# A change to a kernel

A Trainium2 kernel in raw Bass. Each change is traced through the code before it is run; then its result is given, and at the end why.

## The inputs

From the reference program:

~~~python
D_MODEL = 1024
BATCH = 1
SEQ = 256
DEPTH = 2
HEAD_DIM = 64
SWEEP_BLOCK = 128
RMS_EPS = 1e-6
NEG_INF = -1e30
MLA_HEADS = 8
MLA_Q_RANK = 256
MLA_KV_RANK = 128
MLA_NOPE = 64
MLA_ROPE = 32
MLA_V = 64
ROPE_THETA = 10000.0
SWA_HEADS = 8
SWA_KV_HEADS = 2
SWA_WINDOW = 128
MOBA_HEADS = 8
MOBA_BLOCK = 256
MOBA_TOPK = 3
SB_HEADS = 8
REL_BUCKETS = 32
REL_MAX_DIST = 2048
REL_HEADS = 8
N_GROUPS = 4
EXPERTS_PER_GROUP = 8
N_EXPERTS = N_GROUPS * EXPERTS_PER_GROUP
EXPERT_TOPK = 2
D_EXPERT = 256
MOE_CHUNK = 128
N_EVEN = (DEPTH + 1) // 2
N_ODD = DEPTH // 2
SWA_Q_W = SWA_HEADS * HEAD_DIM
SWA_KV_W = SWA_KV_HEADS * HEAD_DIM
IN_EVEN = MLA_Q_RANK + MLA_KV_RANK + MLA_ROPE + SWA_Q_W + 2 * SWA_KV_W
SPLIT_EVEN = (MLA_Q_RANK, MLA_Q_RANK + MLA_KV_RANK, MLA_Q_RANK + MLA_KV_RANK + MLA_ROPE,
              MLA_Q_RANK + MLA_KV_RANK + MLA_ROPE + SWA_Q_W,
              MLA_Q_RANK + MLA_KV_RANK + MLA_ROPE + SWA_Q_W + SWA_KV_W)
_drawn_inputs = setup_inputs
def setup_inputs(seed: int = 0) -> dict:
    key = jax.random.key(seed)
    k = jax.random.split(key, 21)
    f32 = jnp.float32
    nrm = lambda kk, shape, fan_in: jax.random.normal(kk, shape, f32) * fan_in ** -0.5
    gain = lambda kk, shape: 1.0 + 0.05 * jax.random.normal(kk, shape, f32)
    return {
        "x": jax.random.normal(k[0], (BATCH, SEQ, D_MODEL), f32),
        "norm_mix": gain(k[1], (DEPTH, D_MODEL)),
        "norm_ffn": gain(k[2], (DEPTH, D_MODEL)),
        "norm_final": gain(k[3], (D_MODEL,)),
        "rel_bias_table": 0.3 * jax.random.normal(k[4], (REL_BUCKETS, REL_HEADS), f32),
        "w_in_even": nrm(k[5], (N_EVEN, D_MODEL, IN_EVEN), D_MODEL),
        "g_mla_q": gain(k[6], (N_EVEN, MLA_Q_RANK)),
        "g_mla_kv": gain(k[7], (N_EVEN, MLA_KV_RANK)),
        "w_mla_qb": nrm(k[8], (N_EVEN, MLA_Q_RANK, MLA_HEADS * (MLA_NOPE + MLA_ROPE)), MLA_Q_RANK),
        "w_mla_kvb": nrm(k[9], (N_EVEN, MLA_KV_RANK, MLA_HEADS * (MLA_NOPE + MLA_V)), MLA_KV_RANK),
        "swa_sinks": 0.5 * jax.random.normal(k[10], (N_EVEN, SWA_HEADS), f32),
        "w_out_even": nrm(k[11], (N_EVEN, MIX_EVEN, D_MODEL), MIX_EVEN),
        "w_in_odd": nrm(k[12], (N_ODD, D_MODEL, IN_ODD), D_MODEL),
        "w_out_odd": nrm(k[13], (N_ODD, MIX_ODD, D_MODEL), MIX_ODD),
        "moe_w_group": nrm(k[14], (DEPTH, D_MODEL, N_GROUPS), D_MODEL),
        "moe_b_group": 0.01 * jax.random.normal(k[15], (DEPTH, N_GROUPS), f32),
        "moe_w_router": nrm(k[16], (DEPTH, D_MODEL, N_EXPERTS), D_MODEL),
        "moe_b_router": 0.01 * jax.random.normal(k[17], (DEPTH, N_EXPERTS), f32),
        "moe_w_gate": nrm(k[18], (DEPTH, N_EXPERTS, D_MODEL, D_EXPERT), D_MODEL),
        "moe_w_up": nrm(k[19], (DEPTH, N_EXPERTS, D_MODEL, D_EXPERT), D_MODEL),
        "moe_w_down": nrm(k[20], (DEPTH, N_EXPERTS, D_EXPERT, D_MODEL), D_EXPERT),
    }
def setup_inputs(seed=0):
    import zlib
    import numpy as np
    out = dict(_drawn_inputs(seed))
    spreads = {}
    factors = {'moe_b_group': 8.0, 'moe_b_router': 2.816}
    for name, (base, spread) in spreads.items():
        noise = np.random.default_rng([zlib.crc32(name.encode()), seed]).standard_normal(out[name].shape)
        drawn = base * np.exp(spread * noise) if base else spread * noise
        out[name] = __import__('jax').numpy.asarray(drawn.astype(out[name].dtype))
    for name, factor in factors.items():
        out[name] = (out[name] * factor).astype(out[name].dtype)
    return out
~~~

## The kernel

This version passes the check below. Parts that the changes do not touch are left out, as marked.

~~~python
from contextlib import ExitStack
import numpy as np
import concourse.bass as bass
from concourse import mybir
F32 = mybir.dt.float32
I32 = mybir.dt.int32
ALU = mybir.AluOpType
ACT = mybir.ActivationFunctionType
AX = mybir.AxisListType
P = 128
T = 256
TT = T // P
D = 1024
KD = D // P
HALF = D // 2
HEADS = 8
HD = 64
DEPTH = 2
EPS = 1e-6
NEG = -1e30
MLA_QR, MLA_KVR, ROPE = 256, 128, 32
MLA_SCALE = float(HD + ROPE) ** -0.5
HEAD_SCALE = float(HD) ** -0.5
WINDOW = 128
BUCKETS, MAX_DIST = 32, 2048
GROUPS, PER_GROUP = 4, 8
EXPERTS = GROUPS * PER_GROUP
FE = 256
SLOTS = 32
LOT = P // SLOTS
LOTS = EXPERTS // LOT
ROUNDS = T // SLOTS
BUILDS = LOTS + 1
RING = 6
SLOT_COLS = KD * HALF
BLK = T + P
def shape_constants():
    p = np.arange(P)[:, None]
    q = np.arange(P)
    t = np.arange(T)
    parts = {}
    parts["ident"] = (p == q[None]).astype(np.float32)
    parts["earlier"] = (p < q[None]).astype(np.float32)
    parts["ones"] = np.ones((P, P), np.float32)
    parts["stack"] = (p % SLOTS == np.arange(SLOTS)[None]).astype(np.float32)
    parts["iota"] = np.broadcast_to(q.astype(np.float32), (P, P))
    parts["first4"] = np.broadcast_to(np.arange(GROUPS, 0, -1, dtype=np.float32), (P, GROUPS))
    parts["first32"] = np.broadcast_to(np.arange(EXPERTS, 0, -1, dtype=np.float32), (P, EXPERTS))
    parts["slot0"] = np.broadcast_to(SLOTS * np.arange(EXPERTS, dtype=np.float32), (P, EXPERTS))
    parts["limits"] = np.broadcast_to(SLOTS * np.arange(1, ROUNDS, dtype=np.float32), (P, ROUNDS - 1))
    freqs = (np.float32(10000.0) ** (-np.arange(0, ROPE, 2, dtype=np.float32) / np.float32(ROPE))).astype(np.float32)
    ang = np.arange(T, dtype=np.float32)[None, :] * freqs[:, None]
    cos, sin = np.cos(ang).astype(np.float32), np.sin(ang).astype(np.float32)
    one = np.ones((HD, T), np.float32)
    parts["qrope"] = np.concatenate([one, cos, cos, sin, -sin])
    parts["kcos"] = np.concatenate([one, cos, cos, cos, cos])
    parts["ksin"] = np.concatenate([one, -sin, sin, sin, -sin])
    k2, k1 = t[None, :], q[None, :]
    parts["causal"] = np.concatenate([np.where(k2 <= p + P, 0.0, NEG), np.where(k1 <= p, 0.0, NEG)], 1)
    parts["strict"] = np.concatenate([np.where(k2 < p + P, 0.0, NEG), np.where(k1 < p, 0.0, NEG)], 1)
    carry = np.ones((P, BLK))
    carry[:, [T - 1, BLK - 1]] = 0.0
    parts["carry"] = carry
    at, n = {}, 0
    for name, a in parts.items():
        at[name] = (n, n + a.shape[1])
        n += a.shape[1]
    return np.ascontiguousarray(np.concatenate([np.asarray(a, np.float32) for a in parts.values()], 1)), at
def distance_constants():
    dist = T - 1 - np.arange(BLK)
# ... lines 71 to 81 left out
PAR = {}
# ... lines 83 to 87 left out
PAR_COLS = _n
class Banks:
    def __init__(self, nc, ctx):
        self.t = [ctx.enter_context(nc.psum_tensor(f"bank{i}", [P, 512], F32)) for i in range(8)]
        self.full = [ctx.enter_context(nc.semaphore(f"bank{i}_full")) for i in range(8)]
        self.free = [ctx.enter_context(nc.semaphore(f"bank{i}_free")) for i in range(8)]
        self.uses = [0] * 8
        self.at = {}
    def plan(self, key, bank):
        self.at[key] = (bank, self.uses[bank])
        self.uses[bank] += 1
    def begin(self, pe, key):
        b, n = self.at[key]
        if n:
            pe.wait_ge(self.free[b], n)
        return self.t[b]
    def written(self, ins, key):
        ins.then_inc(self.full[self.at[key][0]], 1)
    def read(self, eng, key):
        b, n = self.at[key]
        eng.wait_ge(self.full[b], n + 1)
        return self.t[b]
    def taken(self, eng, key):
        b, n = self.at[key]
        eng.wait_ge(self.free[b], n + 1)
    def release(self, ins, key):
        ins.then_inc(self.free[self.at[key][0]], 1)
class Steps:
    def __init__(self, sem):
        self.sem, self.n = sem, 0
    def __call__(self, eng, ins):
        self.n += 1
        ins.then_inc(self.sem, 1)
        eng.wait_ge(self.sem, self.n)
def trunk(nc, x, stream, kvb, router_w, params, table, consts, onehot, masks, w_gate, w_up, w_down, out, at):
    ctx = ExitStack()
    with ctx:
        def sb(name, shape, dt=F32):
            return ctx.enter_context(nc.sbuf_tensor(name, shape, dt))
        sems = {}
        def sem(name):
            if name not in sems:
                sems[name] = ctx.enter_context(nc.semaphore(name))
            return sems[name]
        B = Banks(nc, ctx)
        bank = B.t
        bias_rows = nc.dram_tensor("bias_rows", [2, HEADS, P * (BLK + 1)], F32, kind="Internal").ap()
# ... lines 135 to 137 left out
        rw = sb("rw", [P, DEPTH, KD, GROUPS + EXPERTS])
# ... lines 139 to 144 left out
        uT = sb("uT", [P, KD, T])
# ... lines 146 to 158 left out
        st = sb("st", [P, 16])
        lg = sb("lg", [P, TT, GROUPS + EXPERTS])
        mem = sb("mem", [P, TT, EXPERTS])
# ... lines 162 to 168 left out
        def view(tile, a, shape):
            flat = tile[:, :, :].rearrange("p a b -> p (a b)")[:, a:a + int(np.prod(shape))]
            names = " ".join("abc"[:len(shape)])
            sizes = dict(zip("abc"[1:], shape[1:]))
            return flat.rearrange(f"p ({names}) -> p {names}", **sizes) if len(shape) > 1 else flat
# ... lines 174 to 180 left out
        wT = view(v2, 3 * TT * P, [T])
        xg = view(bias, 0, [KD, P])
        part = view(bias, D, [2, 512])
        ys = view(bias, 2 * D, [2, HALF])
        def c(name, rows_=slice(0, P)):
            return con[rows_, at[name][0]:at[name][1]]
        def pcol(name, k=None):
            a, b = PAR[name]
            return par[:, a:b] if k is None else par[:, a + k:a + k + 1]
        ident, ones = c("ident"), c("ones")
        def win(s):
            return ring[:, s, :].rearrange("p (k n) -> p k n", k=KD)
        B.plan("rows", 7)
        upto = []
        for l in range(DEPTH):
            for b in range(4):
                B.plan(("uT", l, "mix", b), b)
            if l == 0:
                for i, b in enumerate((4, 5, 6, 7)):
                    B.plan(("low", i), b)
                for i in range(2):
                    B.plan(("swq", i), i)
                B.plan("swk", 2)
                B.plan("ssq", 4)
                B.plan("swv", 3)
                for i in range(4):
                    B.plan(("mq", i), (0, 1, 5, 6)[i])
                for i in range(4):
                    B.plan(("mk", i), (7, 2, 3, 4)[i])
                for i in range(TT):
                    B.plan(("mv", i), i)
            else:
                for i in range(12):
                    B.plan(("in1", i), (4 + i) % 8)
            for n in range(2 * HEADS):
                B.plan(("s", l, n), n % 3)
                B.plan(("t", l, n), 3 + n % 2)
                if n % 2 == 0:
                    B.plan(("o", l, n // 2), 5 + (n // 2) % 3)
            for i in range(4):
                B.plan(("out", l, i), i)
            for b in range(4):
                B.plan(("uT", l, "ffn", b), 4 + b)
            for tt in range(TT):
                B.plan(("route", l, tt), tt)
            B.plan(("rank", l), 2)
            upto.append(list(B.uses))
        moe1 = [2 + LOTS] * 4 + [3 + LOTS] * 2
        moe0 = [1] * RING
        land = {("in", 0): [0] * RING, ("moe", 0): [16] * RING,
                ("in", 1): [16 + 32 * LOTS] * RING, ("out", 1): [32 + 32 * LOTS] * RING,
                ("moe", 1): [32 + 32 * LOTS] * 4 + [48 + 32 * LOTS] * 2}
        def arrived(eng, phase, s):
            eng.wait_ge(sem(f"slot{s}_landed"), land[phase][s] + 16)
        class Set:
            def __init__(self, name, l, ring_base, land_base, own):
                self.name, self.l, self.free_base, self.land_base = name, l, ring_base, land_base
                self.sel_built = sem(f"{name}_sel_built")
                self.wsel_built = sem(f"{name}_wsel_built")
                self.sel_step = sem(f"{name}_sel_step")
                self.gathered = sem(f"{name}_gathered")
                self.x_ready = sem(f"{name}_x_ready")
                self.w_turned = sem(f"{name}_w_turned")
                self.w_ready = sem(f"{name}_w_ready")
                self.part_ready = sem(f"{name}_part_ready")
                self.summed = sem(f"{name}_summed")
                self.silu_ready = sem(f"{name}_silu_ready")
                self.h_ready = sem(f"{name}_h_ready")
                self.y_done = sem(f"{name}_y_done")
# ... lines 250 to 253 left out
                self.landed = [sem(f"{'more' + str(l) + '_' if own else ''}slot{s}_landed") for s in range(RING)]
                self.freed = [sem(f"{'more' + str(l) + '_' if own else ''}slot{s}_freed") for s in range(RING)]
        main = [Set("moe", l, [n - LOTS * l for n in (moe0, moe1)[l]],
                    [n - 32 * LOTS * l for n in land[("moe", l)]], False) for l in range(DEPTH)]
        more = [Set(f"more{l}", l, [1] * RING, [0] * RING, True) for l in range(DEPTH)]
        PLACING = 3
        AWAY = -65536.0
        def h_complete(eng, i):
            if i == 0:
                eng.wait_ge(sem("x_loaded"), 16 * TT)
            elif i % 2:
                for b in range(4):
                    B.taken(eng, ("out", i // 2, b))
            else:
                eng.wait_ge(sem(f"moe_added{i // 2 - 1}"), 1)
        def pv_done(eng, l, n):
            if n % 2 == 0:
                eng.wait_ge(sem(f"pv_even{l}"), n // 2 + 1)
            else:
                B.read(eng, ("o", l, n // 2))
        def swa_head(n):
            return (n - HEADS) // 2 + 4 * (n % 2)
        def in1_reads(eng, e, which):
            dst = ([qT[:, 2 * i:2 * i + 2, :] for i in (0, 1)] + [kT[:, 2 * i:2 * i + 2, :] for i in (0, 1)]
                   + [v1[:, i, :] for i in range(TT)]
                   + [qT[:, 4 + 2 * i:6 + 2 * i, :] for i in (0, 1)] + [kT[:, 4 + 2 * i:6 + 2 * i, :] for i in (0, 1)]
                   + [v2[:, i, :] for i in range(TT)])
            for i in range(12):
                if i % 2 == which:
                    src = B.read(eng, ("in1", i))
                    o = dst[i]
                    s = src[:, :] if i in (4, 5, 10, 11) else src[:, :].rearrange("p (c t) -> p c t", c=2)
                    if which:
                        ins = e.activation(o, s, ACT.Copy)
                    else:
                        ins = e.tensor_copy(o, s)
                    B.release(ins, ("in1", i))
        def act_lot(act, q, it):
            for e in range(LOT):
                act.wait_ge(q.freed[e], q.free_base[e] + 1 + it)
                if e >= 2:
                    act.wait_ge(q.summed, it * LOT + (e - 1))
                nc.scalar.activation(part[:, e % 2, :], bank[e % 2][:, :], ACT.Copy).then_inc(q.part_ready, 1)
            act.wait_ge(q.summed, it * LOT + LOT)
            nc.scalar.activation(sil[:, :, :], bank[2][:, 0:2 * P].rearrange("p (j s) -> p j s", j=2),
                                 ACT.Silu).then_inc(q.silu_ready, 1)
            act.wait_ge(q.y_done, it + 1)
            nc.scalar.activation(ys[:, 0, :], bank[4][:, :], ACT.Copy).then_inc(q.y0_ready, 1)
        def route(dve, V, l, step):
            NG = GROUPS
            def wide(a, n):
                return a.unsqueeze(2).broadcast_to([P, TT, n])
            for tt in range(TT):
                src = B.read(dve, ("route", l, tt))
                ins = V.tensor_tensor(lg[:, tt, :], src[:, 0:NG + EXPERTS], pcol(f"rbias{l}"), ALU.add)
                B.release(ins, ("route", l, tt))
            B.taken(dve, ("route", l, TT - 1))
            G, E = lg[:, :, 0:NG], lg[:, :, NG:]
            best = rt[:, 0, :, 0:8]
            def col(i):
                return best[:, :, i]
            step(dve, V.tensor_reduce(col(0), G, AX.X, ALU.max))
            V.tensor_tensor(rt[:, 1, :, 0:NG], G, wide(col(0), NG), ALU.subtract).then_inc(sem(f"glog_ready{l}"), 1)
            def first_max(x_, top, order, n_, tmp, mark):
                for tt in range(TT):
                    ins = V.scalar_tensor_tensor(out=tmp[:, tt, :], in0=x_[:, tt, :], scalar=best[:, tt, top:top + 1],
                                                 in1=order, op0=ALU.is_equal, op1=ALU.mult)
                step(dve, ins)
                step(dve, V.tensor_reduce(col(1), tmp, AX.X, ALU.max))
                step(dve, V.tensor_tensor(mark, tmp, wide(col(1), n_), ALU.is_equal))
            first_max(G, 0, c("first4"), NG, rt[:, 2, :, 0:NG], rt[:, 3, :, 0:NG])
            step(dve, V.tensor_scalar(rt[:, 2, :, 0:NG], rt[:, 3, :, 0:NG], 1.0, -NEG, ALU.subtract, ALU.mult))
            step(dve, V.tensor_tensor(rt[:, 4, :, :].rearrange("p t (g e) -> p t g e", g=NG),
                                      E.rearrange("p t (g e) -> p t g e", g=NG),
                                      rt[:, 2, :, 0:NG].unsqueeze(3).broadcast_to([P, TT, NG, PER_GROUP]), ALU.add))
            step(dve, V.tensor_reduce(col(2), rt[:, 4, :, :], AX.X, ALU.max))
            first_max(rt[:, 4, :, :], 2, c("first32"), EXPERTS, rt[:, 5, :, :], rt[:, 6, :, :])
            step(dve, V.scalar_tensor_tensor(out=rt[:, 4, :, :], in0=rt[:, 6, :, :], scalar=3.0 * NEG,
                                             in1=rt[:, 4, :, :], op0=ALU.mult, op1=ALU.add))
            step(dve, V.tensor_reduce(col(3), rt[:, 4, :, :], AX.X, ALU.max))
            first_max(rt[:, 4, :, :], 3, c("first32"), EXPERTS, rt[:, 5, :, :], rt[:, 7, :, :])
            V.tensor_tensor(mem[:, :, :], rt[:, 6, :, :], rt[:, 7, :, :], ALU.add).then_inc(sem("members"), 1)
            V.tensor_tensor(st[:, 10:12], col(3), col(2), ALU.subtract).then_inc(sem(f"gap_ready{l}"), 1)
            def marked(dst, i, values):
                for tt in range(TT):
                    ins = V.tensor_tensor_reduce(rt[:, 8 + i, tt, :], rt[:, 6 + i, tt, :], values(tt), 1.0, 0.0,
                                                 ALU.mult, ALU.add, dst[:, tt, i:i + 1])
                return ins
            for i in range(2):
                ins = marked(base, i, lambda tt: c("slot0"))
            step(dve, ins)
            dve.wait_ge(sem(f"gexp_ready{l}"), 1)
            step(dve, V.tensor_reduce(col(4), rt[:, 1, :, 0:NG], AX.X, ALU.add))
            dve.wait_ge(sem(f"gapexp_ready{l}"), 1)
            step(dve, V.scalar_tensor_tensor(out=col(5), in0=st[:, 12:14], scalar=1.0, in1=col(4),
                                             op0=ALU.add, op1=ALU.mult))
            step(dve, V.reciprocal(gate[:, :, 0], col(5)))
            step(dve, V.tensor_tensor(gate[:, :, 1], gate[:, :, 0], st[:, 12:14], ALU.mult))
            src = B.read(dve, ("rank", l))
            for i in range(2):
                marked(rank, i, lambda tt: src[:, tt * EXPERTS:(tt + 1) * EXPERTS])
            ins = V.tensor_reduce(st[:, 14:15], src[:, TT * EXPERTS:(TT + 1) * EXPERTS], AX.X, ALU.max)
            B.release(ins, ("rank", l))
            B.taken(dve, ("rank", l))
        def count_rounds(dve, V, l, step):
            step(dve, V.tensor_scalar(rt[:, 10, 0, 0:ROUNDS - 1], c("limits"), st[:, 14:15], None, ALU.is_lt))
            step(dve, V.tensor_reduce(st[:, 15:16], rt[:, 10, 0, 0:ROUNDS - 1], AX.X, ALU.add))
            V.tensor_scalar(nrounds[:, :], st[:, 15:16], 1.0, None, ALU.add).then_inc(sem(f"rounds_known{l}"), 1)
        def placing(V, later):
            over, pos, under = rt[:, 11, :, 0:2], rt[:, 12, :, 0:2], rt[:, 13, :, 0:2]
            V.tensor_scalar(over, rank[:, :, :], float(SLOTS), AWAY, ALU.is_ge, ALU.mult)
            ins = V.tensor_tensor(pos, base[:, :, :], rank[:, :, :], ALU.add)
            if later:
                yield V.tensor_scalar(under, rank[:, :, :], 0.0, AWAY, ALU.is_lt, ALU.mult)
                yield V.tensor_tensor(over, over, under, ALU.add)
            else:
                yield ins
            yield V.tensor_tensor(cur[:, :, :], pos, over, ALU.add)
        def place(dve, V, step):
            for ins in placing(V, False):
                step(dve, ins)
        def next_round(dve, V, l, r):
            s = sem(f"round_step{l}")
            n = (r - 1) * (PLACING + 1)
            V.tensor_scalar(rank[:, :, :], rank[:, :, :], float(SLOTS), None, ALU.subtract).then_inc(s, 1)
            dve.wait_ge(s, n + 1)
            for k, ins in enumerate(placing(V, True)):
                ins.then_inc(s, 1)
                dve.wait_ge(s, n + k + 2)
        def pick(dve, V, q, n):
            for tt in range(TT):
                ins = V.tensor_scalar(sel[:, tt, :], c("iota"), cur[:, tt, 0:1], None, ALU.is_equal)
            ins.then_inc(q.sel_step, 1)
            dve.wait_ge(q.sel_step, n * 2 + 1)
            for tt in range(TT):
                ins = V.scalar_tensor_tensor(out=sel[:, tt, :], in0=c("iota"), scalar=cur[:, tt, 1:2],
                                             in1=sel[:, tt, :], op0=ALU.is_equal, op1=ALU.add)
            ins.then_inc(q.sel_built, 1)
            for tt in range(TT):
                for i in range(2):
                    ins = V.tensor_scalar(wsel[:, 2 * tt + i, :], c("iota"), cur[:, tt, i:i + 1],
                                          gate[:, tt, i:i + 1], ALU.is_equal, ALU.mult)
            ins.then_inc(q.wsel_built, 1)
            dve.wait_ge(q.wsel_built, n + 1)
            V.tensor_scalar(cur[:, :, :], cur[:, :, :], float(P), None, ALU.subtract).then_inc(q.sel_step, 1)
            dve.wait_ge(q.sel_step, n * 2 + 2)
        def dve_lot(dve, V, q, it, n):
            l = q.l
            gain = par[:, PAR[f"gffn{l}"][0]:PAR[f"gffn{l}"][1]]
            for hf in range(2):
                dve.wait_ge(q.gathered, it * 2 + (hf + 1))
                ks = slice(4 * hf, 4 * hf + 4)
                V.tensor_tensor(xg[:, ks, :], bank[(3, 2)[hf]][:, :].rearrange("p (k s) -> p k s", k=4),
                                gain[:, ks].unsqueeze(2).broadcast_to([P, 4, P]), ALU.mult).then_inc(q.x_ready, 1)
            dve.wait_ge(q.w_turned, it + 1)
            V.tensor_copy(wT[:, :], bank[4][:, 0:T]).then_inc(q.w_ready, 1)
            pick(dve, V, q, n)
            dve.wait_ge(q.silu_ready, it + 1)
            V.tensor_tensor(hT[:, :, :], sil[:, :, :], bank[2][:, 2 * P:4 * P].rearrange("p (j s) -> p j s", j=2),
                            ALU.mult).then_inc(q.h_ready, 1)
            dve.wait_ge(q.freed[RING - 1], q.free_base[RING - 1] + 1 + it)
            V.tensor_copy(ys[:, 1, :], bank[5][:, :]).then_inc(q.y1_ready, 1)
            for hf in range(2):
                for tt in range(TT):
                    dve.wait_ge(q.combined, it * 4 + (2 * hf + tt + 1))
                    dst = h[:, tt, hf * HALF:(hf + 1) * HALF]
                    V.tensor_tensor(dst, dst, bank[6 + tt][:, :], ALU.add).then_inc(q.added, 1)
        def pe_lot(pe, q, it, n):
            def mm(o, lhsT, rhs, start, stop, **kw):
                return nc.tensor.matmul(o, lhsT, rhs, start=start, stop=stop, **kw)
            pe.wait_ge(q.sel_built, n + 1)
            for hf in range(2):
                for k in range(4):
                    for tt in range(TT):
                        src = u[:, tt, :].rearrange("p (d k) -> p k d", k=KD)[:, 4 * hf + k, :]
                        ins = mm(bank[(3, 2)[hf]][:, k * P:(k + 1) * P], src, sel[:, tt, :], tt == 0, tt == TT - 1)
                ins.then_inc(q.gathered, 1)
            pe.wait_ge(q.wsel_built, n + 1)
            for tt in range(TT):
                for i in range(2):
                    ins = mm(bank[4][:, tt * P:(tt + 1) * P], wsel[:, 2 * tt + i, :], ident, i == 0, i == 1)
            ins.then_inc(q.w_turned, 1)
            def total(e):
                pe.wait_ge(q.part_ready, it * LOT + (e + 1))
                for j in range(4):
                    ins = mm(bank[2][:, j * P + e * SLOTS:j * P + (e + 1) * SLOTS],
                             part[:, e % 2, j * P:(j + 1) * P], c("stack"), True, True)
                ins.then_inc(q.summed, 1)
            for e in range(LOT):
# ... lines 443 to 481 left out
            def up_loads(q, it, g):
                for e in range(LOT):
                    sp.wait_ge(q.freed[e], q.free_base[e] + it)
                    half = ring[:, e, :].rearrange("p (w n) -> p w n", w=2)
                    for w, src in enumerate((w_gate, w_up)):
                        one = src[q.l, bass.ds(g * LOT + e, 1)].rearrange("e (p k) f -> p (e k f)", k=KD)
                        sp.dma_start(half[:, w, :], one).then_inc(q.landed[e], 16)
            def down_loads(q, it, g):
                for pair in range(LOT // 2):
                    s = LOT + pair
                    sp.wait_ge(q.freed[s], q.free_base[s] + it)
                    half = ring[:, s, :].rearrange("p (e j n) -> p e j n", e=2, j=2)
                    for e in range(2):
                        one = w_down[q.l, bass.ds(g * LOT + 2 * pair + e, 1)]
                        sp.dma_start(half[:, e], one.rearrange("e (j p) d -> p (e j) d", p=P))\
                          .then_inc(q.landed[s], 16)
            def expert_loads(q, it, g):
                up_loads(q, it, g)
                down_loads(q, it, g)
            def more_rounds(l):
                sp.wait_ge(sem(f"rounds_known{l}"), 1)
                r_end = sp.value_load(nrounds[0:1, 0:1], min_val=1, max_val=ROUNDS)
                with sp.If(r_end > 1):
                    for s in range(RING):
                        sp.wait_ge(main[l].freed[s], main[l].free_base[s] + LOTS * (l + 1))
                    with sp.Fori(1, r_end) as r:
                        with sp.Fori(0, LOTS) as g:
                            expert_loads(more[l], (r - 1) * LOTS + g, g)
                    sp.wait_ge(sem(f"moe_added{l}"), 1)
                with sp.Else():
                    sp.nop()
# ... lines 513 to 544 left out
        def _(pool):
# ... lines 546 to 552 left out
            def spread(w):
                for seg, (a, n) in enumerate(((0, T), (T, P))):
                    src_ap = bass.AP(bias_rows.tensor, w * HEADS * P * (BLK + 1) + P - 1 + seg * P,
                                     [[BLK, P], [P * (BLK + 1), HEADS], [1, n]])
                    pool.dma_start(bias[:, :, a:a + n], src_ap).then_inc(sem("bias_ready"), 16)
# ... lines 558 to 560 left out
            src = [krt[HD:P, i, :].unsqueeze(1).broadcast_to([HD, HEADS, T]) for i in range(2)]
            nc.gpsimd.tensor_tensor(kT[HD:P, :, :], src[0], src[1], ALU.add).then_inc(sem("kr_ready"), 1)
            pool.wait_ge(sem("moe_added0"), 1)
            spread(1)
        @block.scalar
        def _(act):
# ... lines 567 to 569 left out
            act.dma_start(msk[:, :, :], masks).then_inc(sem("tab_loaded"), 16)
            act.dma_start(rw[:, :, :, :], router_w).then_inc(sem("par_loaded"), 16)
            def norm_half(i):
                act.wait_ge(sem("eps_ready"), 1)
                nc.scalar.activation(st[:, 6:7], st[:, 8:9], ACT.Sqrt)
                h_complete(act, i)
                act.wait_ge(sem("h_read"), i)
                nc.scalar.activation(junk[:, :], h[:, 0, :], ACT.Square,
                                     accum_out=st[:, 0:1]).then_inc(sem("ss_act"), 1)
                act.wait_ge(sem("ss_act"), i + 1)
                act.wait_ge(sem("ss_dve"), i + 1)
                nc.scalar.activation(st[:, 2:4], st[:, 0:2], ACT.Sqrt, bias=st[:, 8:9],
                                     scale=1.0 / D).then_inc(sem("std_ready"), 1)
            def normed_tile0(i):
                act.wait_ge(sem("rstd_ready"), i + 1)
                nc.scalar.activation(u[:, 0, :], h[:, 0, :], ACT.Copy, scale=st[:, 4:5])\
                  .then_inc(sem("u0_ready"), 1)
            def uT_banks(l, which):
                for b in (0, 2):
                    src = B.read(act, ("uT", l, which, b))
                    for j in range(2):
                        k = 2 * b + j
                        ins = nc.scalar.activation(uT[:, k, :], src[:, j * T:(j + 1) * T], ACT.Copy,
                                                   scale=pcol(f"g{which}{l}", k))
                    B.release(ins, ("uT", l, which, b))
            for l in range(DEPTH):
# ... lines 596 to 601 left out
                if l == 0:
# ... lines 603 to 612 left out
                    for i in range(4):
                        src = B.read(act, ("mk", i))
                        ins = nc.scalar.activation(kT[0:HD, 2 * i:2 * i + 2, :],
                                                   src[0:HD, :].rearrange("p (c t) -> p c t", c=2), ACT.Copy)
                        B.release(ins, ("mk", i))
                else:
                    in1_reads(act, nc.scalar, 1)
                for i in range(2 * HEADS + 2):
                    if i < 2 * HEADS:
                        j = i % 3
                        if l == 0 or i < HEADS:
                            act.wait_ge(sem(f"max_ready{l}"), i + 1)
                            if i >= 3:
                                B.read(act, ("t", l, i - 3))
                            nc.scalar.activation(pr[:, j, 0:T], sc[:, j, 0:T], ACT.Exp, bias=nm[:, j, 0:1],
                                                 accum_out=nm[:, j, 2:3])
                            ins = nc.scalar.activation(pr[:, j, T:BLK], sc[:, j, T:BLK], ACT.Exp,
                                                       bias=nm[:, j, 1:2], accum_out=nm[:, j, 3:4])
                            if l == 0 and i >= HEADS:
                                hh = swa_head(i)
                                ins = nc.scalar.activation(nm[:, j, 4:6], nm[:, j, 0:2], ACT.Exp,
                                                           bias=pcol("sinks", hh))
                            ins.then_inc(sem(f"exp_ready{l}"), 1)
                        else:
                            m = i - HEADS
                            B.taken(act, ("s", l, i))
                            B.read(act, ("t", l, i - 3))
                            step(act, nc.scalar.activation(pr[:, j, :], sc[:, j, :], ACT.Abs))
                            step(act, nc.scalar.activation(pr[:, j, :], pr[:, j, :], ACT.Exp, scale=-1.0))
                            nc.scalar.activation(pr[:, j, :], pr[:, j, :], ACT.Ln, bias=1.0)\
                              .then_inc(sem("ln_ready"), 1)
                    if l == 1 and HEADS <= i - 1 < 2 * HEADS:
                        n = i - 1
                        act.wait_ge(sem("tail_ready"), n - HEADS + 1)
                        nc.scalar.activation(pr[:, n % 3, :], sc[:, n % 3, :], ACT.Exp)\
                          .then_inc(sem("sb_ready"), 1)
                    if i >= 2:
                        n = i - 2
                        src = B.read(act, ("t", l, n))
                        if n >= 2:
                            pv_done(act, l, n - 2)
                        ins = nc.scalar.activation(pt[:, n % 2, :], src[:, 0:BLK], ACT.Copy)
                        B.release(ins, ("t", l, n))
                norm_half(2 * l + 1)
                normed_tile0(2 * l + 1)
                uT_banks(l, "ffn")
                act.wait_ge(sem(f"glog_ready{l}"), 1)
                nc.scalar.activation(rt[:, 1, :, 0:GROUPS], rt[:, 1, :, 0:GROUPS], ACT.Exp)\
                  .then_inc(sem(f"gexp_ready{l}"), 1)
                act.wait_ge(sem(f"gap_ready{l}"), 1)
                nc.scalar.activation(st[:, 12:14], st[:, 10:12], ACT.Exp).then_inc(sem(f"gapexp_ready{l}"), 1)
                with act.Fori(0, LOTS) as g:
                    act_lot(act, main[l], LOTS * l + g)
                act.wait_ge(sem(f"rounds_known{l}"), 1)
                r_end = act.value_load(nrounds[0:1, 0:1], min_val=1, max_val=ROUNDS)
                with act.If(r_end > 1):
                    with act.Fori(1, r_end) as r:
                        with act.Fori(0, LOTS) as g:
                            act_lot(act, more[l], (r - 1) * LOTS + g)
                with act.Else():
                    act.nop()
            norm_half(2 * DEPTH)
        @block.vector
        def _(dve):
            step = Steps(sem("dve_step"))
            V = nc.vector
            step(dve, V.memset(st[:, 8:9], EPS))
            V.memset(st[:, 9:10], 0.0).then_inc(sem("eps_ready"), 1)
            def bias_over_distances():
                dve.wait_ge(sem("con_loaded"), 16)
                dve.wait_ge(sem("par_loaded"), 32)
                dve.wait_ge(sem("tab_loaded"), 48)
                step(dve, V.tensor_scalar(nsink[:, :], pcol("sinks"), -1.0, None, ALU.mult))
                src = B.read(dve, "rows")
                for w in range(2):
                    ins = V.tensor_tensor(rows[:, w, :], src[0:HEADS, 0:BLK], msk[:, w, :], ALU.add)
                    if w == 0:
                        ins.then_inc(sem("rows_step"), 1)
                B.release(ins, "rows")
            def roots(i):
                h_complete(dve, i)
                V.tensor_tensor_reduce(u[:, 1, :], h[:, 1, :], h[:, 1, :], 1.0, 0.0, ALU.mult, ALU.add,
                                       st[:, 1:2]).then_inc(sem("ss_dve"), 1)
                dve.wait_ge(sem("std_ready"), i + 1)
                V.reciprocal(st[:, 4:6], st[:, 2:4]).then_inc(sem("rstd_ready"), 1)
                dve.wait_ge(sem("rstd_ready"), i + 1)
                dve.wait_ge(sem("ss_dve"), i + 1)
            def norm_turn(i, l, which):
                roots(i)
                V.tensor_scalar(u[:, 1, :], h[:, 1, :], st[:, 5:6], None, ALU.mult).then_inc(sem("u1_ready"), 1)
                if i == 0:
                    bias_over_distances()
# ... lines 705 to 714 left out
            for l in range(DEPTH):
# ... lines 716 to 824 left out
                with dve.If(r_end > 1):
                    with dve.Fori(1, r_end) as r:
# ... lines 827 to 830 left out
                        dve.wait_ge(more[l].added, r * (LOTS * 4))
                    V.memset(st[:, 9:10], 0.0).then_inc(sem(f"moe_added{l}"), 1)
                with dve.Else():
                    dve.wait_ge(main[l].added, LOTS * (l + 1) * 4)
                    V.memset(st[:, 9:10], 0.0).then_inc(sem(f"moe_added{l}"), 1)
            roots(2 * DEPTH)
            dve.wait_ge(sem("gfinal_loaded"), 16)
# ... lines 838 to 842 left out
        def _(pe):
            spent = []
            def carry(ins):
                if spent:
                    ins.then_inc(sem(f"slot{spent.pop()}_freed"), 1)
                return ins
            def mm(o, lhsT, rhs, start, stop, **kw):
                return carry(nc.tensor.matmul(o, lhsT, rhs, start=start, stop=stop, **kw))
            pe.wait_ge(sem("tab_loaded"), 48)
            o = B.begin(pe, "rows")
            B.written(mm(o[0:HEADS, 0:BLK], tab[:, :], hot[:, :], True, True), "rows")
            def turn_u(i, l, which):
                for tt in range(TT):
                    pe.wait_ge(sem(f"u{tt}_ready"), i + 1)
                    if i == 0 and tt == 0:
                        pe.wait_ge(sem("con_loaded"), 16)
                    for b in range(4):
                        o = B.begin(pe, ("uT", l, which, b)) if tt == 0 else bank[B.at[("uT", l, which, b)][0]]
                        for j in range(2):
                            src = u[:, tt, :].rearrange("p (d k) -> p k d", k=KD)[:, 2 * b + j, :]
                            ins = carry(nc.tensor.transpose(o[:, j * T + tt * P:j * T + (tt + 1) * P], src, ident))
                        if tt == TT - 1:
                            B.written(ins, ("uT", l, which, b))
            def turned(l, which, k):
                if k % 2 == 0:
                    B.taken(pe, ("uT", l, which, k // 2))
            def featured(o, w, cols, M, p0=0, first=None):
                for k in range(KD):
                    if first is not None:
                        turned(first, "mix", k)
                    ins = mm(o[p0:p0 + M, :], w[:, k, cols:cols + M], uT[:, k, :], k == 0, k == KD - 1)
                return ins
            def tokened(o, w, tt, cols, n):
                for k in range(KD):
                    ins = mm(o, uT[:, k, tt * P:(tt + 1) * P], w[:, k, cols:cols + n], k == 0, k == KD - 1)
                return ins
            def slot_freed(s):
                spent.append(s)
            for l in range(DEPTH):
# ... lines 882 to 961 left out
                def operands(n):
                    if l == 0 and n < HEADS:
                        return qT[:, n, :], kT[:, n, :]
                    p0 = HD * (n % 2)
                    if l == 0:
                        return swq[p0:p0 + HD, (n - HEADS) // 2, :], swk[p0:p0 + HD, :]
                    return qT[p0:p0 + HD, n // 2, :], kT[p0:p0 + HD, n // 2, :]
                def values(n, tt):
                    if l == 0 and n >= HEADS:
                        return v2[:, tt, HD * (n % 2):HD * (n % 2) + HD]
                    return (v1 if n < HEADS else v2)[:, tt, (n % HEADS) * HD:(n % HEADS + 1) * HD]
                for i in range(2 * HEADS + 3):
                    if i < 2 * HEADS:
                        q_, k_ = operands(i)
                        o = B.begin(pe, ("s", l, i))
                        mm(o[:, 0:T], q_[:, P:T], k_, True, True)
                        B.written(mm(o[:, T:BLK], q_[:, 0:P], k_[:, 0:P], True, True), ("s", l, i))
                    n = i - 2
                    if 0 <= n < 2 * HEADS:
# ... lines 981 to 983 left out
                        else:
                            pe.wait_ge(sem("sb_ready"), n - HEADS + 1)
                        o = B.begin(pe, ("t", l, n))
                        nc.tensor.transpose(o[:, 0:P], pr[:, j, T:BLK], ident)
                        nc.tensor.transpose(o[:, P:2 * P], pr[:, j, 0:P], ident)
                        ins = nc.tensor.transpose(o[:, 2 * P:3 * P], pr[:, j, P:2 * P], ident)
                        B.written(ins, ("t", l, n))
                    n = i - 3
                    if n >= 0:
                        B.taken(pe, ("t", l, n))
                        p0 = HD * (n % 2)
                        o = B.begin(pe, ("o", l, n // 2)) if n % 2 == 0 else bank[B.at[("o", l, n // 2)][0]]
                        mm(o[p0:p0 + HD, 0:T], values(n, 0), pt[:, n % 2, 0:T], True, True)
                        ins = mm(o[p0:p0 + HD, P:T], values(n, 1), pt[:, n % 2, T:BLK], False, True,
                                 skip_group_check=True)
                        if n % 2 == 0:
                            ins.then_inc(sem(f"pv_even{l}"), 1)
                        else:
                            B.written(ins, ("o", l, n // 2))
                for n in range(HEADS):
                    B.taken(pe, ("o", l, n))
                for i in range(4):
                    tt, hf = i // 2, i % 2
                    s = LOT + hf
                    if tt == 0:
                        arrived(pe, ("in", 0) if l == 0 else ("out", 1), s)
                    o = B.begin(pe, ("out", l, i))
                    for k in range(KD):
                        ins = mm(o[:, :], oT[:, k, tt * P:(tt + 1) * P], win(s)[:, k, :], k == 0, k == KD - 1)
                    B.written(ins, ("out", l, i))
                    if tt == 1:
                        slot_freed(s)
                turn_u(2 * l + 1, l, "ffn")
                outs = [B.begin(pe, ("route", l, tt)) for tt in range(TT)]
                for k in range(KD):
                    turned(l, "ffn", k)
                    for tt in range(TT):
                        ins = mm(outs[tt][:, 0:GROUPS + EXPERTS], uT[:, k, tt * P:(tt + 1) * P], rw[:, l, k, :],
                                 k == 0, k == KD - 1)
                        if k == KD - 1:
                            B.written(ins, ("route", l, tt))
                pe.wait_ge(sem("members"), l + 1)
                o = B.begin(pe, ("rank", l))
                mm(o[:, 0:EXPERTS], c("earlier"), mem[:, 0, :], True, True)
                mm(o[:, EXPERTS:2 * EXPERTS], ones, mem[:, 0, :], True, False)
                mm(o[:, EXPERTS:2 * EXPERTS], c("earlier"), mem[:, 1, :], False, True)
                mm(o[:, 2 * EXPERTS:3 * EXPERTS], ones, mem[:, 0, :], True, False)
                ins = mm(o[:, 2 * EXPERTS:3 * EXPERTS], ones, mem[:, 1, :], False, True)
                B.written(ins, ("rank", l))
                for b in range(8):
                    pe.wait_ge(B.free[b], upto[l][b])
                with pe.Fori(0, LOTS) as g:
                    pe_lot(pe, main[l], LOTS * l + g, BUILDS * l + g)
                pe.wait_ge(sem(f"rounds_known{l}"), 1)
                r_end = pe.value_load(nrounds[0:1, 0:1], min_val=1, max_val=ROUNDS)
                with pe.If(r_end > 1):
                    for s in range(RING):
                        pe.sem_inc(more[l].freed[s], 1)
                    pe.wait_ge(main[l].added, LOTS * (l + 1) * 4)
                    with pe.Fori(1, r_end) as r:
                        with pe.Fori(0, LOTS) as g:
                            pe_lot(pe, more[l], (r - 1) * LOTS + g, (r - 1) * BUILDS + g)
                with pe.Else():
                    pe.nop()
                pe.wait_ge(sem(f"moe_added{l}"), 1)
def _stream(inp):
    def cols(w, parts):
        return np.ascontiguousarray(np.concatenate([w[:, a:b] for a, b in parts], 1)).reshape(P, -1)
    w0 = inp["w_in_even"][0]
    kr = MLA_QR + MLA_KVR
# ... lines 1054 to 1056 left out
    slots = [cols(w0, [(0, kr), a, b, b, a, b, a, a, b])]
    heads = [(qs + HD * n, qs + HD * (n + 1)) for i in range(4) for n in (i, 4 + i)]
    slots.append(cols(w0, heads))
    ks = qs + HEADS * HD
    wq = inp["w_mla_qb"][0].reshape(2, P, HEADS, HD + ROPE)
    wq = np.concatenate([wq, wq[..., HD:]], -1).transpose(1, 0, 2, 3).reshape(P, -1)
    slots.append(np.concatenate([cols(w0, [(ks, ks + 256)]), wq], 1))
    wo = inp["w_out_even"][0].reshape(16, HD, D)
    order = list(range(8)) + [n for i in range(4) for n in (8 + i, 12 + i)]
    wo = wo[order].reshape(KD, P, D).transpose(1, 0, 2)
    slots += [wo[:, :, i * HALF:(i + 1) * HALF].reshape(P, -1) for i in range(2)]
    w1 = inp["w_in_odd"][0]
    slots += [cols(w1, [(512 * i, 512 * i + 512)]) for i in range(6)]
    wo = inp["w_out_odd"][0].reshape(KD, P, D).transpose(1, 0, 2)
    slots += [wo[:, :, i * HALF:(i + 1) * HALF].reshape(P, -1) for i in range(2)]
    return np.ascontiguousarray(np.stack(slots))
def kernel(**inputs):
# ... lines 1074 to 1076 left out
    consts, at = shape_constants()
# ... lines 1078 to 1080 left out
    def put(name, v):
        par[:, PAR[name][0]:PAR[name][1]] = v
# ... lines 1083 to 1090 left out
    rw = np.concatenate([inp["moe_w_group"], inp["moe_w_router"]], -1).reshape(DEPTH, P, KD, GROUPS + EXPERTS)
# ... lines 1092 to 1100 left out
    args = [nc.dram_tensor(k, v.shape, mybir.dt.from_np(v.dtype), kind="ExternalInput").ap() for k, v in arrays.items()]
    out = nc.dram_tensor("out", (1, T, D), F32, kind="ExternalOutput").ap()
# ... lines 1103 to 1106 left out
~~~

## The check

Each version is built for the chip and then run in the instruction-level simulator with its race detector on. The run must end, and the outputs must be finite and agree with the reference within bounds. A version can fail by a data race, a semaphore race, a deadlock, NaN or inf, wrong values, a read of memory that it has not written, or a refusal by the build. The simulator fills memory that was never written with NaN and refuses most reads of bytes that still belong to an earlier tile.

## Change 1, to the kernel above

~~~diff
--- before.py
+++ after.py
@@ -25,6 +25,7 @@
 BUCKETS, MAX_DIST = 32, 2048
 GROUPS, PER_GROUP = 4, 8
 EXPERTS = GROUPS * PER_GROUP
+NR = GROUPS + EXPERTS
 FE = 256
 SLOTS = 32
 LOT = P // SLOTS
@@ -221,8 +222,8 @@
                 B.plan(("out", l, i), i)
             for b in range(4):
                 B.plan(("uT", l, "ffn", b), 4 + b)
-            for tt in range(TT):
-                B.plan(("route", l, tt), tt)
+            B.plan(("route parts", l), 1)
+            B.plan(("route", l), 0)
             B.plan(("rank", l), 2)
             upto.append(list(B.uses))
         moe1 = [2 + LOTS] * 4 + [3 + LOTS] * 2
@@ -303,11 +304,14 @@
             NG = GROUPS
             def wide(a, n):
                 return a.unsqueeze(2).broadcast_to([P, TT, n])
-            for tt in range(TT):
-                src = B.read(dve, ("route", l, tt))
-                ins = V.tensor_tensor(lg[:, tt, :], src[:, 0:NG + EXPERTS], pcol(f"rbias{l}"), ALU.add)
-                B.release(ins, ("route", l, tt))
-            B.taken(dve, ("route", l, TT - 1))
+            src = B.read(dve, ("route parts", l))
+            V.tensor_copy(part[0:NR, 0, 0:T], src[0:NR, 0:T]).then_inc(sem("logits0_ready"), 1)
+            src = B.read(dve, ("route", l))
+            rb = pcol(f"rbias{l}").unsqueeze(1).broadcast_to([P, TT, NR])
+            ins = V.tensor_tensor(lg[:, :, :], src[:, 0:TT * HD].rearrange("p (t n) -> p t n", t=TT)[:, :, 0:NR],
+                                  rb, ALU.add)
+            B.release(ins, ("route", l))
+            B.taken(dve, ("route", l))
             G, E = lg[:, :, 0:NG], lg[:, :, NG:]
             best = rt[:, 0, :, 0:8]
             def col(i):
@@ -397,6 +401,7 @@
             dve.wait_ge(q.wsel_built, n + 1)
             V.tensor_scalar(cur[:, :, :], cur[:, :, :], float(P), None, ALU.subtract).then_inc(q.sel_step, 1)
             dve.wait_ge(q.sel_step, n * 2 + 2)
+            V.memset(st[:, 9:10], 0.0)
         def dve_lot(dve, V, q, it, n):
             l = q.l
             gain = par[:, PAR[f"gffn{l}"][0]:PAR[f"gffn{l}"][1]]
@@ -656,6 +661,9 @@
                 norm_half(2 * l + 1)
                 normed_tile0(2 * l + 1)
                 uT_banks(l, "ffn")
+                src = B.read(act, ("route parts", l))
+                nc.scalar.activation(part[HD:HD + NR, 0, 0:T], src[HD:HD + NR, 0:T], ACT.Copy)\
+                  .then_inc(sem("logits1_ready"), 1)
                 act.wait_ge(sem(f"glog_ready{l}"), 1)
                 nc.scalar.activation(rt[:, 1, :, 0:GROUPS], rt[:, 1, :, 0:GROUPS], ACT.Exp)\
                   .then_inc(sem(f"gexp_ready{l}"), 1)
@@ -1014,14 +1022,20 @@
                     if tt == 1:
                         slot_freed(s)
                 turn_u(2 * l + 1, l, "ffn")
-                outs = [B.begin(pe, ("route", l, tt)) for tt in range(TT)]
+                o = B.begin(pe, ("route parts", l))
                 for k in range(KD):
                     turned(l, "ffn", k)
+                    p0 = HD * (k % 2)
+                    ins = mm(o[p0:p0 + NR, 0:T], rw[:, l, k, :], uT[:, k, :], k < 2, k >= KD - 2)
+                B.written(ins, ("route parts", l))
+                o = B.begin(pe, ("route", l))
+                for which in range(2):
+                    pe.wait_ge(sem(f"logits{which}_ready"), l + 1)
+                    p0 = HD * which
                     for tt in range(TT):
-                        ins = mm(outs[tt][:, 0:GROUPS + EXPERTS], uT[:, k, tt * P:(tt + 1) * P], rw[:, l, k, :],
-                                 k == 0, k == KD - 1)
-                        if k == KD - 1:
-                            B.written(ins, ("route", l, tt))
+                        ins = mm(o[:, tt * HD:tt * HD + NR], part[p0:p0 + NR, 0, tt * P:(tt + 1) * P],
+                                 ident[p0:p0 + NR, p0:p0 + NR], which == 0, which == 1, skip_group_check=True)
+                B.written(ins, ("route", l))
                 pe.wait_ge(sem("members"), l + 1)
                 o = B.begin(pe, ("rank", l))
                 mm(o[:, 0:EXPERTS], c("earlier"), mem[:, 0, :], True, True)
~~~

### Trace

1. Hunks in order.
- `NR = GROUPS + EXPERTS` is 36.
- The plan drops `("route", l, tt)` on banks 0 and 1, and adds `("route parts", l)` on bank 1 and `("route", l)` on bank 0.
- `route` on the Vector engine copies bank 1 partitions 0:36 into `part` with `logits0_ready`, then reads bank 0 into `lg`.
- `pick` gains a memset of `st[:, 9:10]`.
- The Scalar engine copies bank 1 partitions 64:100 into `part` with `logits1_ready`.
- The PE computes transposed logits in bank 1 as two partial sums, then sums and turns them in bank 0.

2. First product, shapes. `ins = mm(o[p0:p0 + NR, 0:T], rw[:, l, k, :], uT[:, k, :], k < 2, k >= KD - 2)` has K=128, M=36, N=256. At k=0 the output is partitions 0:36, at k=1 it is 64:100, at k=6 and k=7 the groups end. The widths fit one bank, and the start partitions are 0 and 64.
Could the start at k=1 clear the first group's bits? The Trainium skill's PSUM page bounds the clear by bank and by the 32-partition quadrants written. Partitions 0:36 touch quadrants 0 and 1, while 64:100 touch 2 and 3. The two open groups are independent, so this closes.

3. Reads of bank 1. `B.written(ins, ("route parts", l))` sits on the k=7 matmul, and matmuls complete in program order, so both halves are finished when it fires. The Vector engine reads partitions 0:36 and the Scalar engine 64:100, at possibly the same time. These are different quadrants of the bank, which do not collide. Both engines first go through `B.read` for this key.

4. Who owns the bytes of `part`? It is `view(bias, D, [2, 512])`, so it aliases the attention bias. The new writes come after the "out" banks of the same layer were consumed (`h_complete` in `norm_half(2 * l + 1)`), and those follow the scores and their bias use. In layer 1 the refill `spread(1)` waits for `moe_added0`, and the attention of that layer comes before the route. Rows 0:36 and 64:100, columns 0:256, are all written before the PE reads them, through `pe.wait_ge(sem(f"logits{which}_ready"), l + 1)`. Each semaphore gets one increment a layer, values 1 and 2. No unwritten read here.

5. Second product, in bank 0. The operands are `part[p0:p0 + NR, 0, ...]` (K=36, M=128) and `ident[p0:p0 + NR, p0:p0 + NR]`, both starting at partition p0, a 36 by 36 identity. Output columns are 0:36 for tt=0 and 64:100 for tt=1. The reader views 128 columns as two of 64 and takes 36 of each, which matches; `rb` broadcasts to [128, 2, 36], as does `lg`.

6. Flags of that product, in issue order:
- which=0, tt=0: start True, columns 0:36 written, bits set.
- which=0, tt=1: start True, same bank, all four quadrants. The bits of the whole bank are cleared, then those of columns 64:100 are set.
- which=1, tt=0: start False on columns 0:36. Their bits are clear.
- which=1, tt=1: start False on columns 64:100. Their bits are set, so it adds.

Does the third matmul add? By the Trainium skill's PSUM page, a matmul without the first flag overwrites where the bit is clear. It therefore overwrites the even-k partial sum, and token tile 0 keeps only the odd-k half of its logits. The `skip_group_check=True` silences a group check and does not alter the bits. This yields finite wrong logits for 128 tokens, hence wrong experts and gates, if the run goes on to the outputs.

7. Releases of bank 1. The removed loop carried `B.release(ins, ("route", l, tt))` for tt=0 and tt=1, one of them on bank 1. The new code has `B.release(ins, ("route", l))`, which is bank 0. For `("route parts", l)` the Vector copy ends in `.then_inc(sem("logits0_ready"), 1)` and the Scalar copy in `.then_inc(sem("logits1_ready"), 1)`. Neither touches `B.free[1]`. Unchanged omitted lines cannot name the new key.

8. Does anything wait for that release? `plan` counts the use: `self.uses[bank] += 1`, and `upto.append(list(B.uses))` follows. Bank 1 in layer 0 holds uT mix 1, swq 1, mq 1, mv 1, scores n = 1, 4, 7, 10, 13 (five uses), out 1 and route parts: 1+1+1+1+5+1+1 = 11. So `upto[0][1]` is 11. One release per ordinary use gives 10.

9. The waiting point, before the expert loop on the PE: `for b in range(8): pe.wait_ge(B.free[b], upto[l][b])`. At b=0 the count is complete, with the new "route" release in place. At b=1 the PE waits for 11 while the semaphore stands at 10. Could a later release supply it? The next planned use of bank 1 is layer 1's uT mix, which the PE itself must write after this wait. The expert lots use their own semaphores such as `summed` and `freed`, never `B.free`. The PE stays there.
Could an omitted passing line release bank 1 twice? `begin` relies on `wait_ge(self.free[b], n)` meaning exactly n finished uses, and the printed releases are one per key, so no surplus is in evidence.

10. Consequences on the others. The Vector engine in its first lot waits for `q.gathered`, which only the PE increments, and the Scalar engine waits in `act_lot` for `q.freed[0]`. Sync cannot continue past its waits on freed slots. All four are held.

11. Is the PE able to get that far? Bank 1's begin waits for the 10 prior releases; the logits semaphores come from copies that need only `full[1]`. The Vector engine waits for `("route", l)` after issuing its copy, and the Scalar copy needs nothing from bank 0. The PE reaches `members` and "rank" on bank 2, and `B.release(ins, ("rank", l))` lets that count complete. The sole missing count is bank 1.

12. The memset in `pick`. It writes zero to `st[:, 9:10]`, whose printed writers are all Vector memsets of zero; no printed Scalar read uses column 9. The instruction after it in `dve_lot` waits for `silu_ready`, and the following `pick` waits on its own later increment. The value never changes. No finding rests on it.

13. Weighing. Two faults stand. The cleared bits of step 6 give wrong logits, but no output is produced from them, since the missing release of step 9 stops layer 0 before its first expert lot on every schedule. The forecast is a hang of the PE on bank 1's free semaphore at 10 of 11, with wrong values as the second choice should an unseen surplus release exist.

Verdict before the run: it deadlocks (chance of passing: 2 in 100).

### Result

The version failed with a data race.

~~~text
PsumBankConflict: PSUM bank conflict (core 0): PE WRITE(bank0) and the earlier PE WRITE(bank0) both use PSUM bank 0, partitions 0-31, and nothing orders them: the earlier instruction is PE instruction #312 and engine PE is only synchronized with PE instructions through #310. PSUM collision: two Tensor Engine matmuls from different row tiles (stationary operands at SBUF partitions 0 and 64, tiling mode 64x128) write the same PSUM bank quadrant (partitions 0-127 and 0-127) without ordering. The PE array runs different row tiles of one tiling mode concurrently; on trn2 this is NRT error 1004 (PSUM_COLLISION) at 4 or more fp32 columns per matmul and silently wrong sums at 1-2 columns.
Prior Instruction I-2627 :  PE Matmult out=[dt.float32@bank0_set+64:[[512, 128], [1, 36]]] in=[dt.float32@con_set:[[2539, 36], [1, 36]], dt.float32@bias_set+1152:[[3072, 36], [1, 128]]] start_tensor_calc=True stop_tensor_calc=False tile_size=(64, 128) tile_position=(0, 0) 
Current Instruction I-2629 :  PE Matmult wait:S[logits1_ready]>=1 out=[dt.float32@bank0_set:[[512, 128], [1, 36]]] in=[dt.float32@con_set+162560:[[2539, 36], [1, 36]], dt.float32@bias_set+197632:[[3072, 36], [1, 128]]] start_tensor_calc=False stop_tensor_calc=True tile_size=(64, 128) tile_position=(64, 0) 
~~~

## Trying a fix

No trace step found this collision. I-2627 is PE #312: the which=0, tt=1 matmul, tile_position (0, 0), writing bank0 from column 64. I-2629 is which=1, tt=0, row tile (64, 0), writing the same bank and quadrants. Its wait on logits1_ready orders a Scalar copy, while PE is synchronized with itself only through #310. The added second-product matmul set this off. The repair uses the last which=0 matmul's completion increment and a PE wait before which=1; queue order cannot supply that, and waiting at the single tile switch suffices. Steps 6 and 9 found two further faults. Start must be true only at which=0, tt=0. Bank 1 needs one release after both readers; the first which=1 matmul follows both logits waits, so it can carry it.

~~~diff
--- before.py
+++ after.py
@@ -1032,8 +1032,15 @@
                 for which in range(2):
                     pe.wait_ge(sem(f"logits{which}_ready"), l + 1)
+                    if which == 1:
+                        pe.wait_ge(sem("logits0_turned"), l + 1)
                     p0 = HD * which
                     for tt in range(TT):
                         ins = mm(o[:, tt * HD:tt * HD + NR], part[p0:p0 + NR, 0, tt * P:(tt + 1) * P],
-                                 ident[p0:p0 + NR, p0:p0 + NR], which == 0, which == 1, skip_group_check=True)
+                                 ident[p0:p0 + NR, p0:p0 + NR], which == 0 and tt == 0, which == 1,
+                                 skip_group_check=True)
+                        if which == 1 and tt == 0:
+                            B.release(ins, ("route parts", l))
+                    if which == 0:
+                        ins.then_inc(sem("logits0_turned"), 1)
                 B.written(ins, ("route", l))
                 pe.wait_ge(sem("members"), l + 1)
~~~

The new wait puts all row-tile-0 writes before row-tile-64 writes. One start clears bank 0; each column block then overwrites once and adds once. Bank 1's free count becomes 11, after both reads and after the ten counted releases, so the wait before the expert loop passes. Risks are one more semaphore, the handling of the second column block without a start, and left-out readers of column 9 of `st`. These weigh less than the three closed faults. Chance of passing: 87 in 100.

The patched version passed the check.

The run confirms that the three repairs together pass; it tests none of them alone, and the patched version was not run on a chip. The patch cures the fault and gives up the overlap of the two row tiles in the second product.

## Why change 1 failed

The rule that decides the case is in the message and in the Trainium skill's PSUM page: different row tiles must not write one bank and quadrant at the same time. Disjoint columns do not help. The page reports error 1004 at four or more columns; here there are 36. A chip would be harmed too.

Before the change every route product contracted over all 128 partitions, so a single row tile served, and each token tile had its own bank.

The trace in hindsight. Step 5 went wrong: "both starting at partition p0" was recorded as a shape match, and the row tile that each start selects was left out. Step 6 then reasoned in issue order, as if all four writes were ordered. The PSUM page excepts row tiles, and the printed `p0 = HD * which` beside a common output `o[:, ...]` shows the pair.

Steps 6 and 9 found two further real faults by the printed code and the PSUM page, though no run showed either. In the patched version the only start is at `which == 0 and tt == 0`, so no second start clears tile 0's bits. `B.release(ins, ("route parts", l))` supplies the eleventh release of bank 1. The ten other releases of bank 1 in layer 0 stand in left-out lines; that they are exactly ten rests on one release for each planned use, which `begin` assumes.

Step 13 ranked the hang first, but the PE issues the colliding products before it reaches that wait.

To carry over. When a change makes small-K matmuls read operands at different start partitions, check whether their row tiles write the same PSUM bank and quadrant with no wait on completion between them, whether or not they form one sum. A wait on another engine's copy orders the PE writes already in flight only if that copy itself came after their completion.
